# PSUM access ordering and PE row layout in the token mixer: attention-head evacuation, score matmuls, PEER score banks

A Trainium2 kernel in raw Bass, reviewed for correctness before it was run.

## The reference

~~~python
import math
import jax, jax.numpy as jnp
from jax import lax
import numpy as np
D_MODEL = 1024
BATCH = 1
SEQ = 256
DEPTH = 2
HEAD_DIM = 64
FOX_HEADS = 4
SB_HEADS = 4
MLA_HEADS = 4
MLA_Q_RANK = 256
MLA_KV_RANK = 128
MLA_NOPE_DIM = 64
MLA_ROPE_DIM = 32
MLA_V_DIM = 128
ROPE_THETA = 10000.0
BLOCK_Q = 128
FOX_W = FOX_HEADS * HEAD_DIM
SB_W = SB_HEADS * HEAD_DIM
MLA_W = MLA_HEADS * MLA_V_DIM
MIX_W = FOX_W + SB_W + MLA_W
IN_SPLITS = (FOX_W, FOX_W, FOX_W, FOX_HEADS, SB_W, SB_W, SB_W, MLA_Q_RANK, MLA_KV_RANK, MLA_ROPE_DIM)
IN_W = sum(IN_SPLITS)
PEER_HEADS = 8
PEER_NKEYS = 128
PEER_EXPERTS = PEER_NKEYS * PEER_NKEYS
PEER_QDIM = 128
PEER_TOPK = 16
TOKEN_CHUNK = 128
PLE_DIM = 256
EPS = 1e-6
kernel_name = "hymba_fox_stickbreak_mla_peer_trunk"
def rms_norm(x, g):
    xf = x.astype(jnp.float32)
    y = xf * lax.rsqrt(jnp.mean(xf * xf, axis=-1, keepdims=True) + EPS)
    return (y * g.astype(jnp.float32)).astype(x.dtype)
def apply_rope(x, pos):
    half = MLA_ROPE_DIM // 2
    inv_freq = ROPE_THETA ** (-jnp.arange(half, dtype=jnp.float32) / half)
    ang = pos.astype(jnp.float32)[..., None] * inv_freq
    ang = ang.reshape(ang.shape[:2] + (1,) * (x.ndim - 3) + (half,))
    cos, sin = jnp.cos(ang), jnp.sin(ang)
    xf = x.astype(jnp.float32)
    x1, x2 = xf[..., :half], xf[..., half:]
    return jnp.concatenate([x1 * cos - x2 * sin, x1 * sin + x2 * cos], axis=-1).astype(x.dtype)
def _split_heads(t, n_heads):
    b, s, _ = t.shape
    return t.reshape(b, s, n_heads, -1).transpose(0, 2, 1, 3)
def _merge_blocks(out):
    nb, b, h, bq, d = out.shape
    return out.transpose(1, 0, 3, 2, 4).reshape(b, nb * bq, h * d)
def causal_softmax_attention(q, k, v, scale, cum_log_f=None):
    s_len = q.shape[2]
    kpos = jnp.arange(s_len)
    def block(i):
        start = i * BLOCK_Q
        qb = lax.dynamic_slice_in_dim(q, start, BLOCK_Q, axis=2)
        qpos = start + jnp.arange(BLOCK_Q)
        logits = jnp.einsum('bhqd,bhkd->bhqk', qb, k, preferred_element_type=jnp.float32) * scale
        if cum_log_f is not None:
            fq = lax.dynamic_slice_in_dim(cum_log_f, start, BLOCK_Q, axis=2)
            logits = logits + fq[..., :, None] - cum_log_f[..., None, :]
        logits = jnp.where(kpos[None, :] <= qpos[:, None], logits, -jnp.inf)
        w = jax.nn.softmax(logits, axis=-1)
        return jnp.einsum('bhqk,bhkd->bhqd', w.astype(v.dtype), v)
    return _merge_blocks(lax.map(block, jnp.arange(s_len // BLOCK_Q)))
def stick_breaking_attention(q, k, v):
    s_len = q.shape[2]
    kpos = jnp.arange(s_len)
    scale = HEAD_DIM ** -0.5
    def block(i):
        start = i * BLOCK_Q
        qb = lax.dynamic_slice_in_dim(q, start, BLOCK_Q, axis=2)
        qpos = start + jnp.arange(BLOCK_Q)
        z = jnp.einsum('bhqd,bhkd->bhqk', qb, k, preferred_element_type=jnp.float32) * scale
        strict = kpos[None, :] < qpos[:, None]
        log_beta = jax.nn.log_sigmoid(z)
        log_one_minus = jnp.where(strict, jax.nn.log_sigmoid(-z), 0.0)
        rest = lax.cumsum(log_one_minus, axis=3, reverse=True) - log_one_minus
        w = jnp.where(strict, jnp.exp(log_beta + rest), 0.0)
        return jnp.einsum('bhqk,bhkd->bhqd', w.astype(v.dtype), v)
    return _merge_blocks(lax.map(block, jnp.arange(s_len // BLOCK_Q)))
def mla_attention(c_q, c_kv, k_rope, pos, q_norm_g, w_uq, kv_norm_g, w_ukv):
    b, s, _ = c_q.shape
    q = (rms_norm(c_q, q_norm_g) @ w_uq).reshape(b, s, MLA_HEADS, MLA_NOPE_DIM + MLA_ROPE_DIM)
    q_nope, q_rot = q[..., :MLA_NOPE_DIM], q[..., MLA_NOPE_DIM:]
    q_rot = apply_rope(q_rot, pos)
    kv = (rms_norm(c_kv, kv_norm_g) @ w_ukv).reshape(b, s, MLA_HEADS, MLA_NOPE_DIM + MLA_V_DIM)
    k_nope, v = kv[..., :MLA_NOPE_DIM], kv[..., MLA_NOPE_DIM:]
    k_rot = jnp.broadcast_to(apply_rope(k_rope, pos)[:, :, None, :], (b, s, MLA_HEADS, MLA_ROPE_DIM))
    q_full = jnp.concatenate([q_nope, q_rot], axis=-1).transpose(0, 2, 1, 3)
    k_full = jnp.concatenate([k_nope, k_rot], axis=-1).transpose(0, 2, 1, 3)
    v = v.transpose(0, 2, 1, 3)
    return causal_softmax_attention(q_full, k_full, v, (MLA_NOPE_DIM + MLA_ROPE_DIM) ** -0.5)
def token_mixer(h, pos, w_in, b_forget, q_norm_g, w_uq, kv_norm_g, w_ukv, out_norm_g, w_o):
    proj = h @ w_in
    offsets = [int(o) for o in np.cumsum(IN_SPLITS)[:-1]]
    fq, fk, fv, f_logit, sq, sk, sv, c_q, c_kv, k_rope = jnp.split(proj, offsets, axis=-1)
    log_f = jax.nn.log_sigmoid(f_logit.astype(jnp.float32) + b_forget.astype(jnp.float32))
    cum_log_f = jnp.cumsum(log_f, axis=1).transpose(0, 2, 1)
    y_fox = causal_softmax_attention(_split_heads(fq, FOX_HEADS), _split_heads(fk, FOX_HEADS),
                                     _split_heads(fv, FOX_HEADS), HEAD_DIM ** -0.5, cum_log_f)
    y_sb = stick_breaking_attention(_split_heads(sq, SB_HEADS), _split_heads(sk, SB_HEADS),
                                    _split_heads(sv, SB_HEADS))
    y_mla = mla_attention(c_q, c_kv, k_rope, pos, q_norm_g, w_uq, kv_norm_g, w_ukv)
    g_fox, g_sb, g_mla = jnp.split(out_norm_g, [FOX_W, FOX_W + SB_W])
    y = jnp.concatenate([rms_norm(y_fox, g_fox), rms_norm(y_sb, g_sb), rms_norm(y_mla, g_mla)], axis=-1)
    return y @ w_o
def peer_ffn(h, w_query, sub_keys, expert_u, expert_v):
    b, s, d = h.shape
    n_chunks = (b * s) // TOKEN_CHUNK
    half = PEER_QDIM // 2
    def chunk(xc):
        c = xc.shape[0]
        q = (xc @ w_query).reshape(c, PEER_HEADS, 2, half)
        scores = jnp.einsum('chpd,hpnd->chpn', q, sub_keys, preferred_element_type=jnp.float32)
        s1, i1 = lax.top_k(scores[:, :, 0], PEER_TOPK)
        s2, i2 = lax.top_k(scores[:, :, 1], PEER_TOPK)
        cand_s = (s1[..., :, None] + s2[..., None, :]).reshape(c, PEER_HEADS, PEER_TOPK * PEER_TOPK)
        cand_id = (i1[..., :, None] * PEER_NKEYS + i2[..., None, :]).reshape(c, PEER_HEADS, PEER_TOPK * PEER_TOPK)
        top_s, top_j = lax.top_k(cand_s, PEER_TOPK)
        ids = jnp.take_along_axis(cand_id, top_j, axis=-1)
        gate = jax.nn.softmax(top_s, axis=-1)
        u = expert_u[ids]
        pre = jnp.einsum('chkd,cd->chk', u, xc, preferred_element_type=jnp.float32)
        act = gate * jax.nn.gelu(pre, approximate=False)
        return jnp.einsum('chk,chkd->cd', act.astype(expert_v.dtype), expert_v[ids])
    out = lax.map(chunk, h.reshape(n_chunks, TOKEN_CHUNK, d))
    return out.reshape(b, s, d)
def per_layer_embedding(h, p_i, w_ple, ple_norm_g, w_ple_gate):
    gate = jax.nn.sigmoid((rms_norm(h, ple_norm_g) @ w_ple_gate).astype(jnp.float32))
    return (gate * (p_i @ w_ple).astype(jnp.float32)).astype(h.dtype)
def setup_inputs(seed: int = 0) -> dict:
    key = jax.random.key(seed)
    ks = jax.random.split(key, 24)
    f32 = jnp.float32
    def normal(k, shape, scale):
        return jax.random.normal(k, shape, f32) * scale
    def gain(k, shape):
        return 1.0 + 0.02 * jax.random.normal(k, shape, f32)
    return {
        "x": normal(ks[0], (BATCH, SEQ, D_MODEL), 1.0),
        "p": normal(ks[1], (DEPTH, BATCH, SEQ, PLE_DIM), 1.0),
        "positions": jnp.broadcast_to(jnp.arange(SEQ, dtype=jnp.int32), (BATCH, SEQ)),
        "norm_mix_g": gain(ks[2], (DEPTH, D_MODEL)),
        "w_in": normal(ks[3], (DEPTH, D_MODEL, IN_W), D_MODEL ** -0.5),
        "b_forget": jax.random.uniform(ks[4], (DEPTH, FOX_HEADS), f32, 1.0, 5.0),
        "mla_q_norm_g": gain(ks[5], (DEPTH, MLA_Q_RANK)),
        "w_uq": normal(ks[6], (DEPTH, MLA_Q_RANK, MLA_HEADS * (MLA_NOPE_DIM + MLA_ROPE_DIM)), MLA_Q_RANK ** -0.5),
        "mla_kv_norm_g": gain(ks[7], (DEPTH, MLA_KV_RANK)),
        "w_ukv": normal(ks[8], (DEPTH, MLA_KV_RANK, MLA_HEADS * (MLA_NOPE_DIM + MLA_V_DIM)), MLA_KV_RANK ** -0.5),
        "mix_out_norm_g": gain(ks[9], (DEPTH, MIX_W)),
        "w_o": normal(ks[10], (DEPTH, MIX_W, D_MODEL), MIX_W ** -0.5),
        "norm_ffn_g": gain(ks[11], (DEPTH, D_MODEL)),
        "peer_w_query": normal(ks[12], (DEPTH, D_MODEL, PEER_HEADS * PEER_QDIM), D_MODEL ** -0.5),
        "peer_sub_keys": normal(ks[13], (DEPTH, PEER_HEADS, 2, PEER_NKEYS, PEER_QDIM // 2), (PEER_QDIM // 2) ** -0.5),
        "peer_u": normal(ks[14], (DEPTH, PEER_EXPERTS, D_MODEL), D_MODEL ** -0.5),
        "peer_v": normal(ks[15], (DEPTH, PEER_EXPERTS, D_MODEL), PEER_HEADS ** -0.5),
        "w_ple": normal(ks[16], (DEPTH, PLE_DIM, D_MODEL), PLE_DIM ** -0.5),
        "ple_norm_g": gain(ks[17], (DEPTH, D_MODEL)),
        "w_ple_gate": normal(ks[18], (DEPTH, D_MODEL, D_MODEL), D_MODEL ** -0.5),
        "final_norm_g": gain(ks[19], (D_MODEL,)),
    }
def reference(x, p, positions, norm_mix_g, w_in, b_forget, mla_q_norm_g, w_uq, mla_kv_norm_g, w_ukv,
              mix_out_norm_g, w_o, norm_ffn_g, peer_w_query, peer_sub_keys, peer_u, peer_v,
              w_ple, ple_norm_g, w_ple_gate, final_norm_g):
    h = x
    for i in range(DEPTH):
        h = h + token_mixer(rms_norm(h, norm_mix_g[i]), positions, w_in[i], b_forget[i],
                            mla_q_norm_g[i], w_uq[i], mla_kv_norm_g[i], w_ukv[i],
                            mix_out_norm_g[i], w_o[i])
        h = h + peer_ffn(rms_norm(h, norm_ffn_g[i]), peer_w_query[i], peer_sub_keys[i], peer_u[i], peer_v[i])
        h = h + per_layer_embedding(h, p[i], w_ple[i], ple_norm_g[i], w_ple_gate[i])
    return rms_norm(h, final_norm_g)
_drawn_inputs = setup_inputs
def setup_inputs(seed=0):
    import zlib
    import numpy as np
    out = dict(_drawn_inputs(seed))
    spreads = {}
    factors = {'mla_q_norm_g': 2.987, 'ple_norm_g': 24.427, 'final_norm_g': 8.086}
    for name, (base, spread) in spreads.items():
        noise = np.random.default_rng([zlib.crc32(name.encode()), seed]).standard_normal(out[name].shape)
        drawn = base * np.exp(spread * noise) if base else spread * noise
        out[name] = __import__('jax').numpy.asarray(drawn.astype(out[name].dtype))
    for name, factor in factors.items():
        out[name] = (out[name] * factor).astype(out[name].dtype)
    return out
~~~

## The kernel before

This version failed with a data race:

~~~text
PsumBankConflict: PSUM bank conflict (core 0): Activation READ(bank4) and the earlier DVE READ(bank4) both use PSUM bank 6, partitions 0-31, and nothing orders them: the earlier instruction is DVE instruction #33 and engine Activation is only synchronized with DVE instructions through #32. Two engines may not access one 2048-byte PSUM bank within the same 32-partition quadrant at the same time, reads included and whether or not their bytes overlap (here partitions 0-127 on DVE and 0-127 on Activation): the bank is one single-ported RAM per partition and the hardware does not arbitrate. On trn2 the NEFF runs to completion and NRT reports TRAINIUM_NC_ERROR_TYPE_PSUM_COLLISION (NRT_EXEC_COMPLETED_WITH_ERR, code 1004), a colliding read can return corrupted data and a colliding Activation or DVE write is mostly dropped; measured for every pairing of a PE write, an Activation read or write and a DVE read or write in one block, clean across quadrants and across banks. Order the two with a semaphore wait, or put them on different banks. (neuron-cc's scheduler fences such pairs, in a pass concourse does not run; Tile serializes the accesses to each PSUM bank.)
Prior Instruction I-6875 : DVE TensorTensor wait:S[weight_used]>=8 out=[dt.float32@zf_set:[[12, 128], [1, 4]]] in=[dt.float32@bank4_set+256:[[512, 128], [1, 4]], dt.float32@fb_set:[[8, 128], [1, 4]]] op=AluOpType.add  update:S[dve_done]++1
[cut]
~~~

Parts that the change does not touch are left out, as marked.

~~~python
from contextlib import ExitStack
import numpy as np
import concourse.bass as bass
from concourse import mybir
ALU = mybir.AluOpType
ACT = mybir.ActivationFunctionType
AX_X = mybir.AxisListType.X
F32 = mybir.dt.float32
I32 = mybir.dt.int32
U32 = mybir.dt.uint32
P = 128
D = 1024
KT = D // P
SEQ, TILES, DEPTH = 256, 2, 2
STEPS = DEPTH * TILES
HEADS, HD = 4, 64
NOPE, ROPE, VD = 64, 32, 128
QK = NOPE + ROPE
QR, KVR = 256, 128
FOX_SCALE, MLA_SCALE = HD ** -0.5, QK ** -0.5
IN_W = 3 * 256 + 4 + 3 * 256 + QR + KVR + ROPE
EPS = 1e-6
PH, NKEY, TOPK = 8, 128, 16
EXPERTS = NKEY * NKEY
PAIRS = PH * TOPK
RING, GROUP = 8, 4
GROUPS = PAIRS // GROUP
WRING, WSLOT = 4, 2048
NEG = -1e30
HALF = ROPE // 2
C_ID, C_LE, C_GT, C_ONE, C_CAUSAL, C_STRICT, C_SEL, C_FREQ, C_IOTA = 0, 128, 256, 384, 512, 640, 768, 1280, 1296
C_W = 1312
G_MIX, G_Q, G_KV, G_OUT, G_PLE, G_W = 0, 8, 10, 11, 19, 27
MIX_LOADS = [("in", k) for k in range(KT)] + [("latent", 0)] + [("out", k) for k in range(KT // 2)] + \
            [("query", k) for k in range(KT // 2)] + [("keys", 0)]
EMBED_LOADS = [("ple", 0)] + [("gate", k) for k in range(KT // 2)]
def layer_tile(s):
    return s // TILES, s % TILES
def weight_order():
    order = [(kind, k, 0) for kind, k in MIX_LOADS]
    for w in range(STEPS):
        if w >= 1:
            order += [(kind, k, w - 1) for kind, k in EMBED_LOADS]
        if w + 1 < STEPS:
            order += [(kind, k, w + 1) for kind, k in MIX_LOADS]
    return order + [(kind, k, STEPS - 1) for kind, k in EMBED_LOADS]
class Shares:
    def __init__(self, stream, step, turns):
# ... lines 49 to 58 left out
MIX_TURNS, EMBED_TURNS = 25, 3
def window_turns(w):
    n = (EMBED_TURNS if w >= 1 else 0) + (MIX_TURNS if w + 1 < STEPS else 0)
    return n + 1
def share_out(stream, step, a, b):
    if a % 2 and a < b:
# ... lines 65 to 72 left out
class Stream:
    def __init__(self, eng, body):
        self.eng, self.body = eng, body
    def group(self, step, i, half):
        self.body(step, i, half)
    def loop(self, step, lo, hi):
        with self.eng.Fori(lo, hi) as i:
            for half in range(2):
                self.body(step, i, half)
    def __call__(self, step, a, b):
        share_out(self, step, a, b)
# ... lines 84 to 98 left out
def trunk(nc, x, p_t, pos, gains, forget_b, ffn_g, final_g, w_in, w_latent, w_out, w_query, keys,
          rows, w_ple, w_gate, consts, out):
    with ExitStack() as ctx:
        def sb(name, shape, dt=F32):
            return ctx.enter_context(nc.sbuf_tensor(name, shape, dt))
        def sem(name):
            return ctx.enter_context(nc.semaphore(name))
# ... lines 106 to 113 left out
        wb = sb("wb", [P, 2048])
        cst = sb("cst", [P, C_W])
        gn = sb("gn", [P, DEPTH, G_W])
        fb = sb("fb", [P, DEPTH, HEADS])
        gffn = sb("gffn", [P, DEPTH, D])
        gfin = sb("gfin", [P, D])
        pT = sb("pT", [P, DEPTH * 2, SEQ])
        posi = sb("posi", [P, TILES], I32)
        posf = sb("posf", [P, TILES])
        ang = sb("ang", [P, TILES, HALF])
        turns_n = sb("turns_n", [P, TILES, HALF])
        sin = sb("sin", [P, TILES, HALF])
        cos = sb("cos", [P, TILES, HALF])
        qTf = sb("qTf", [P, 2, P])
        kTf = sb("kTf", [P, 2, SEQ])
        qTs = sb("qTs", [P, 2, P])
        kTs = sb("kTs", [P, 2, SEQ])
        vf = sb("vf", [P, TILES, 256])
        vs = sb("vs", [P, TILES, 256])
        qTm = sb("qTm", [P, HEADS, P])
        kTm = sb("kTm", [P, HEADS, SEQ])
        vm = sb("vm", [P, TILES, HEADS, VD])
        zf = sb("zf", [P, 3, HEADS])
        logf = sb("logf", [P, TILES, HEADS])
        F8 = sb("F8", [P, HEADS])
        FT = sb("FT", [HEADS, SEQ])
        lat = sb("lat", [P, QR + KVR])
        latT = sb("latT", [P, 3, P])
        qf = sb("qf", [P, HEADS, QK])
        kf = sb("kf", [P, HEADS, QK])
        rot = sb("rot", [P, HEADS + 1, ROPE])
        rot_p = sb("rot_p", [P, 4, HEADS + 1, HALF])
        rotated = sb("rotated", [P, HEADS + 1, ROPE])
        peak = sb("peak", [P, 2, HEADS])
        den = sb("den", [P, 2, HEADS])
        ssq = sb("ssq", [P, 3])
        inv = sb("inv", [P, 4, 3])
        top_v = sb("top_v", [P, 2 * PH, TOPK])
# ... lines 152 to 165 left out
        acc = ctx.enter_context(nc.psum_tensor("acc", [P, 2, 512], F32))
        bank = [ctx.enter_context(nc.psum_tensor(f"bank{i}", [P, 512], F32)) for i in range(6)]
        ident = cst[:, C_ID:C_ID + P]
        tri_le = cst[:, C_LE:C_LE + P]
        tri_gt = cst[:, C_GT:C_GT + P]
        ones = cst[:, C_ONE:C_ONE + P]
        causal = cst[:, C_CAUSAL:C_CAUSAL + P]
        strict = cst[:, C_STRICT:C_STRICT + P]
        iota = cst[:, C_IOTA:C_IOTA + TOPK]
        fox_s = wa[:, 0:1024].rearrange("p (h k) -> p h k", h=HEADS)
        probsT = wa[:, 1024:2048].rearrange("p (t c) -> p t c", t=2)
        soft = wa[:, 0:1024].rearrange("p (t c) -> p t c", t=2)
        logb = wb[:, 0:1024].rearrange("p (t c) -> p t c", t=2)
        lom = wb[:, 1024:2048].rearrange("p (t c) -> p t c", t=2)
        mla_s = wb[:, 0:1024].rearrange("p (h k) -> p h k", h=HEADS)
        gate_s = wb[:, 0:1024]
        queryT = y[:, :].rearrange("p (h c) -> p h c", h=PH)
        score_bank = [bank[0], bank[1], bank[4], bank[5]]
        def score(hp):
            return score_bank[hp // 4][:, hp % 4 * P:hp % 4 * P + P]
        consts_in = sem("consts_in")
        late_in = sem("late_in")
        weight_in = [sem(f"weight_in{i}") for i in range(WRING)]
        weight_used = sem("weight_used")
        row_in = [sem(f"row_in{i}") for i in range(RING)]
        dotted = sem("dotted")
        gelued = sem("gelued")
        weighted = sem("weighted")
        diag_ready = sem("diag_ready")
        row_used = sem("row_used")
        acc_init = sem("acc_init")
        acc_read = sem("acc_read")
        ids_ready = sem("ids_ready")
        gate_ready = sem("gate_ready")
        dve_done = sem("dve_done")
        act_done = sem("act_done")
        angles_ready = sem("angles_ready")
        trig_ready = sem("trig_ready")
        normed = sem("normed")
        turned = sem("turned")
        hT_ready = sem("hT_ready")
        heads_ready = sem("heads_ready")
        forget_in = sem("forget_in")
        forget_ln = sem("forget_ln")
        logf_ready = sem("logf_ready")
        cum_ready = sem("cum_ready")
        latT_ready = sem("latT_ready")
        latent_copied = sem("latent_copied")
        rotated_ready = sem("rotated_ready")
        full_turned = sem("full_turned")
        full_ready = sem("full_ready")
        scored = sem("scored")
        peak_ready = sem("peak_ready")
        probs_ready = sem("probs_ready")
        probs_turned = sem("probs_turned")
        probsT_ready = sem("probsT_ready")
        stick_scored = sem("stick_scored")
# ... lines 223 to 239 left out
        def waiter(eng):
            seen = {}
            def next_of(s, n=1):
                seen[s.name] = seen.get(s.name, 0) + n
                eng.wait_ge(s, seen[s.name])
            return next_of
        @block.sync
        def _(sp):
            for dst, src in ((h[:, 0, :], x[0:P, :]), (cst[:], consts), (gn[:], gains),
                             (fb[:], forget_b.partition_broadcast(P)), (posi[:], pos)):
                sp.dma_start(dst, src).then_inc(consts_in, 16)
            source = {
                "in": lambda l, k: w_in[l, k * P:(k + 1) * P, :],
# ... lines 253 to 259 left out
            for n, (kind, k, s) in enumerate(order):
# ... lines 261 to 263 left out
                if len(src.shape) == 3:
                    dst = wring[:, n % WRING, :].rearrange("p (a n) -> p a n", a=2)
                else:
                    dst = wring[:, n % WRING, 0:src.shape[1]]
                sp.dma_start(dst, src).then_inc(weight_in[n % WRING], 16)
                if n == WRING - 1:
                    for dst, src in ((h[:, 1, :], x[P:2 * P, :]), (gffn[:], ffn_g.partition_broadcast(P)),
                                     (gfin[:], final_g.partition_broadcast(P)),
                                     (pT[:], p_t.rearrange("(a p) s -> p a s", p=P))):
                        sp.dma_start(dst, src).then_inc(late_in, 16)
            for t in range(TILES):
                sp.wait_ge(result_ready, t + 1)
# ... lines 276 to 290 left out
        def _(pe):
            next_of = waiter(pe)
            used = [0]
            def weights():
                n = used[0]
                pe.wait_ge(weight_in[n % WRING], 16 * (n // WRING + 1))
                return wring[:, n % WRING, :]
            def release(last):
                used[0] += 1
                last.then_inc(weight_used, 1)
            def experts(step, i, half):
                for j in range(half * GROUP, half * GROUP + GROUP):
                    pe.wait_ge(diag_ready, step * PAIRS + i * RING + j + 1)
                    for c in range(2):
                        last = pe.matmul(acc[:, c, :], diag[:, j, :], ring[:, j, D + c * 512:D + c * 512 + 512],
                                         start=False, stop=True, skip_group_check=True)
                    last.then_inc(row_used, 1)
            def begin(w):
                if w == STEPS:
                    return
                if w >= 1:
                    pe.wait_ge(acc_read, 2 * w)
                for c in range(2):
                    pe.matmul(acc[:, c, :], ident, h[:, w % 2, c * 512:c * 512 + 512],
                              start=True, stop=True, skip_group_check=True)
            def turn_rows(src):
                for k in range(KT):
                    last = pe.transpose(bank[k // 4][:, k % 4 * P:k % 4 * P + P], src[:, k * P:(k + 1) * P], ident)
                last.then_inc(turned, 1)
            def rows_times(wide, banks, slabs, turn):
                for k in range(slabs // 2):
                    w = weights()
                    for a in range(2):
                        for c in range(2):
                            last = pe.matmul(banks[c][:, :], wide(2 * k + a), w[:, a * D + c * 512:a * D + c * 512 + 512],
                                             start=(k == 0 and a == 0), stop=(2 * k + a == slabs - 1),
                                             skip_group_check=True)
                    release(last)
                    if slabs == KT and k == 1:
                        turn()
                return last
            def head_scores(s, qT, kT, width, fox):
                l, t = layer_tile(s)
                for kt in range(t + 1):
                    for hd in range(HEADS):
                        o = bank[kt][:, hd * P:(hd + 1) * P]
                        keys_at = slice(kt * P, (kt + 1) * P)
                        if fox:
                            b = hd % 2 * HD
                            pe.matmul(o, qT[b:b + HD, hd // 2, :], kT[b:b + HD, hd // 2, keys_at], start=True, stop=False)
                            last = pe.matmul(o, cst[0:HEADS, C_SEL + hd * P:C_SEL + (hd + 1) * P], FT[:, keys_at],
                                             start=False, stop=True)
                        else:
                            last = pe.matmul(o, qT[0:width, hd, :], kT[0:width, hd, keys_at], start=True, stop=True)
                last.then_inc(scored, 1)
            def turn_probs(s, src):
                l, t = layer_tile(s)
                next_of(probs_ready, HEADS)
                for kt in range(t + 1):
                    for hd in range(HEADS):
                        last = pe.transpose(bank[2 + kt][:, hd * P:(hd + 1) * P], src[:, hd, kt * P:(kt + 1) * P], ident)
                last.then_inc(probs_turned, 1)
            def weigh(s, dst, src, v, width):
                l, t = layer_tile(s)
                for hd in range(HEADS):
                    for kt in range(t + 1):
                        last = pe.matmul(dst[:, hd * width:(hd + 1) * width], src[:, kt, hd * P:(hd + 1) * P],
                                         v(kt, hd), start=(kt == 0), stop=(kt == t))
                last.then_inc(attended, 1)
            def mix(s, turn):
# ... lines 361 to 367 left out
                for k in range(KT):
                    w = weights()
                    a, z = k == 0, k == KT - 1
                    for i, (b, col) in enumerate([(b, c) for b in (2, 3) for c in range(4)]):
                        c0 = (0 if b == 2 else 772) + col * P
                        pe.matmul(bank[b][:, col * P:(col + 1) * P], w[:, c0:c0 + P], hT[:, k, :],
                                  start=(a and col == 0), stop=z, skip_group_check=True)
                    pe.matmul(bank[4][:, 0:260], hT[:, k, :], w[:, 512:772], start=a, stop=z, skip_group_check=True)
                    pe.matmul(bank[4][:, 260:420], hT[:, k, :], w[:, 1796:1956], start=False, stop=z, skip_group_check=True)
                    last = pe.matmul(bank[5][:, :], hT[:, k, :], w[:, 1284:1796], start=a, stop=z, skip_group_check=True)
                    release(last)
                    if k % 2 and k < KT - 1:
                        turn()
                turn()
                next_of(logf_ready)
                pe.matmul(bank[0][:, 0:HEADS], tri_le, logf[:, t, :], start=True, stop=(t == 0))
                if t:
                    pe.matmul(bank[0][:, 0:HEADS], ones, logf[:, 0, :], start=False, stop=True)
                pe.matmul(bank[0][0:HEADS, P:2 * P], logf[:, t, :], tri_le, start=True, stop=(t == 0))
                if t:
                    pe.matmul(bank[0][0:HEADS, P:2 * P], logf[:, 0, :], ones, start=False, stop=True)
                next_of(normed)
                for k in range(3):
                    last = pe.transpose(bank[1][:, k * P:(k + 1) * P], lat[:, k * P:(k + 1) * P], ident)
                last.then_inc(cum_ready, 1)
                turn()
                next_of(latT_ready)
                next_of(heads_ready, 6)
                w = weights()
                for k in range(2):
                    pe.matmul(bank[2][:, 0:384], latT[:, k, :], w[:, k * 384:(k + 1) * 384], start=(k == 0), stop=(k == 1))
                for c in range(2):
                    last = pe.matmul(bank[3 + c][:, 0:384], latT[:, 2, :], w[:, 768 + c * 384:768 + (c + 1) * 384],
                                     start=True, stop=True)
                release(last)
                turn()
                head_scores(s, qTf, kTf, HD, True)
                next_of(rotated_ready)
                next_of(latent_copied, 5)
                for b, src in ((4, qf), (5, kf)):
                    for hd in range(HEADS):
                        last = pe.transpose(bank[b][0:QK, hd * P:(hd + 1) * P], src[:, hd, :], ident)
                last.then_inc(full_turned, 1)
                turn()
                turn_probs(s, fox_s)
                for kt in range(t + 1):
                    for hd in range(HEADS):
                        b = hd % 2 * HD
                        last = pe.matmul(bank[kt][:, hd * P:(hd + 1) * P], kTs[b:b + HD, hd // 2, kt * P:(kt + 1) * P],
                                         qTs[b:b + HD, hd // 2, :], start=True, stop=True)
                last.then_inc(stick_scored, 1)
                turn()
                next_of(probsT_ready, t + 1)
                next_of(full_ready, 2)
                weigh(s, bank[4], probsT, lambda kt, hd: vf[:, kt, hd * HD:(hd + 1) * HD], HD)
                next_of(lom_ready)
                for kt in range(t + 1):
                    last = pe.matmul(bank[2 + kt][:, :], tri_gt, lom[:, kt, :], start=True, stop=(kt == t))
                    for later in range(kt + 1, t + 1):
                        last = pe.matmul(bank[2 + kt][:, :], ones, lom[:, later, :], start=False, stop=(later == t))
                last.then_inc(rest_ready, 1)
                turn()
                head_scores(s, qTm, kTm, QK, False)
                next_of(stick_ready)
                weigh(s, bank[4][:, 256:512], soft, lambda kt, hd: vs[:, kt, hd * HD:(hd + 1) * HD], HD)
                turn()
                turn_probs(s, mla_s)
                turn()
                next_of(probsT_ready, t + 1)
                weigh(s, bank[5], probsT, lambda kt, hd: vm[:, kt, hd, :], VD)
                turn()
                next_of(normed)
# ... lines 440 to 448 left out
                for k in range(KT // 2):
                    w = weights()
                    for a in range(2):
                        for hd in range(PH):
                            last = pe.matmul(bank[2 + hd // 4][:, hd % 4 * P:hd % 4 * P + P],
                                             w[:, a * D + hd * P:a * D + (hd + 1) * P], hT[:, 2 * k + a, :],
                                             start=(k == 0 and a == 0 and hd % 4 == 0),
                                             stop=(k == KT // 2 - 1 and a == 1), skip_group_check=True)
                    release(last)
                    if k == 1:
# ... lines 459 to 461 left out
                w = weights()
                for hp in range(2 * PH):
                    b = hp % 2 * 64
                    last = pe.matmul(score(hp), queryT[b:b + 64, hp // 2, :], w[b:b + 64, hp // 2 * P:(hp // 2 + 1) * P],
                                     start=True, stop=True)
                release(last)
                for _ in range(6):
# ... lines 469 to 482 left out
        def _(act):
            next_of = waiter(act)
            def experts(step, i, half):
                j0 = half * GROUP
                cols = bass.ds(i * RING + j0, GROUP)
                act.wait_ge(dotted, step * PAIRS + i * RING + j0 + GROUP)
                act.activation(gel[:, j0:j0 + GROUP], pre[:, j0:j0 + GROUP], ACT.Gelu).then_inc(gelued, 1)
                act.wait_ge(gelued, step * GROUPS + 2 * i + half + 1)
                for j in range(j0, j0 + GROUP):
                    last = act.activation(act_w[:, j:j + 1], gate[:, step % 2, bass.ds(i * RING + j, 1)], ACT.Copy,
                                          scale=gel[:, j:j + 1])
                last.then_inc(weighted, 1)
                act.wait_ge(weighted, step * GROUPS + 2 * i + half + 1)
                for j in range(j0, j0 + GROUP):
                    act.activation(diag[:, j, :], ident, ACT.Copy, scale=act_w[:, j:j + 1]).then_inc(diag_ready, 1)
            def begin(w):
                if w < STEPS:
                    act.wait_ge(gate_ready, w + 1)
            def exps(s, src, slot, scale):
                l, t = layer_tile(s)
                next_of(peak_ready)
                for hd in range(HEADS):
                    act.activation(src[:, hd, 0:(t + 1) * P], src[:, hd, 0:(t + 1) * P], ACT.Exp,
                                   bias=peak[:, slot, hd:hd + 1], scale=scale,
                                   accum_out=den[:, slot, hd:hd + 1]).then_inc(probs_ready, 1)
            def copy_probsT(s):
                l, t = layer_tile(s)
                next_of(probs_turned)
                for kt in range(t + 1):
                    act.activation(probsT[:, kt, :], bank[2 + kt][:, :], ACT.Copy).then_inc(probsT_ready, 1)
            def mix(s, turn):
                l, t = layer_tile(s)
                here = slice(t * P, (t + 1) * P)
                if s == 0:
                    act.wait_ge(angles_ready, 2)
                    act.activation(sin[:], ang[:], ACT.Sin).then_inc(trig_ready, 1)
                    act.activation(cos[:], turns_n[:], ACT.Sin).then_inc(trig_ready, 1)
                turn()
                for _ in range(4):
                    turn()
                wait_products(act, "in", s)
                for dst, src in ((qTf[:], bank[2][:, 0:256].rearrange("p (g c) -> p g c", g=2)),
                                 (kTf[:, :, here], bank[2][:, 256:512].rearrange("p (g c) -> p g c", g=2)),
                                 (qTs[:], bank[3][:, 0:256].rearrange("p (g c) -> p g c", g=2)),
                                 (kTs[:, :, here], bank[3][:, 256:512].rearrange("p (g c) -> p g c", g=2)),
                                 (vf[:, t, :], bank[4][:, 0:256]), (vs[:, t, :], bank[5][:, 0:256])):
                    act.activation(dst, src, ACT.Copy).then_inc(heads_ready, 1)
                next_of(forget_in)
                act.activation(zf[:, 2, :], zf[:, 1, :], ACT.Exp, scale=-1.0).then_inc(act_done, 1)
                next_of(act_done)
                act.activation(zf[:, 2, :], zf[:, 2, :], ACT.Ln, bias=1.0).then_inc(forget_ln, 1)
                turn()
                turn()
                wait_products(act, "latent", s)
                q3 = bank[2][:, 0:384].rearrange("p (h c) -> p h c", h=HEADS)
                act.activation(qf[:, :, 0:NOPE], q3[:, :, 0:NOPE], ACT.Copy).then_inc(latent_copied, 1)
                for c in range(2):
                    kv = bank[3 + c][:, 0:384].rearrange("p (h c) -> p h c", h=2)
                    act.activation(kf[:, 2 * c:2 * c + 2, 0:NOPE], kv[:, :, 0:NOPE], ACT.Copy).then_inc(latent_copied, 1)
                    act.activation(vm[:, t, 2 * c:2 * c + 2, :], kv[:, :, NOPE:NOPE + VD], ACT.Copy).then_inc(latent_copied, 1)
                turn()
                exps(s, fox_s, 0, FOX_SCALE)
                next_of(full_turned)
                act.activation(qTm[0:QK, :, :], bank[4][0:QK, :].rearrange("p (h c) -> p h c", h=HEADS),
                               ACT.Copy).then_inc(full_ready, 1)
                act.activation(kTm[0:QK, :, here], bank[5][0:QK, :].rearrange("p (h c) -> p h c", h=HEADS),
                               ACT.Copy).then_inc(full_ready, 1)
                turn()
                copy_probsT(s)
# ... lines 552 to 576 left out
                for c in range(2):
                    act.activation(queryT[:, 4 * c:4 * c + 4, :], bank[2 + c][:, :].rearrange("p (h c) -> p h c", h=4),
                                   ACT.Copy).then_inc(query_ready, 1)
                turn()
                turn()
# ... lines 582 to 594 left out
        def _(dve):
            next_of = waiter(dve)
            def link(ins):
                ins.then_inc(dve_done, 1)
                next_of(dve_done)
            def experts(step, i, half):
                for j in range(half * GROUP, half * GROUP + GROUP):
                    dve.wait_ge(row_in[j], (step * (PAIRS // RING) + i + 1) * 16)
                    u = ring[:, j, 0:D]
# ... lines 604 to 623 left out
            def copy_hT(gain):
                next_of(turned)
                for c in range(2):
# ... lines 627 to 632 left out
                    ins.then_inc(hT_ready, 1)
            def peaks(s, dst, slot, scale, fox):
                l, t = layer_tile(s)
                next_of(scored)
                for kt in range(t + 1):
                    src = bank[kt][:, :].rearrange("p (h k) -> p h k", h=HEADS)
                    o = dst[:, :, kt * P:(kt + 1) * P]
                    mask = causal.unsqueeze(1).broadcast_to([P, HEADS, P])
                    if fox:
# ... lines 642 to 646 left out
                    else:
                        link(dve.tensor_copy(o, src))
                link(dve.tensor_reduce(peak[:, slot, :], dst[:, :, 0:(t + 1) * P], AX_X, ALU.max))
                dve.tensor_scalar(peak[:, slot, :], peak[:, slot, :], -scale, None, ALU.mult).then_inc(peak_ready, 1)
            def normalised(dst, src, slot, width):
                next_of(probs_ready, HEADS)
                link(dve.reciprocal(den[:, slot, :], den[:, slot, :]))
                link(dve.tensor_tensor(dst, src.rearrange("p (h c) -> p h c", h=HEADS),
                                       den[:, slot, :].unsqueeze(2).broadcast_to([P, HEADS, width]), ALU.mult))
            def angles():
                link(dve.tensor_copy(posf[:], posi[:]))
                for t in range(TILES):
                    link(dve.tensor_scalar(ang[:, t, :], cst[:, C_FREQ:C_FREQ + HALF], posf[:, t:t + 1], None, ALU.mult))
                magic = 1.5 * 2.0 ** 23
                link(dve.tensor_scalar(turns_n[:], ang[:], float(1 / (2 * np.pi)), magic, ALU.mult, ALU.add))
# ... lines 662 to 668 left out
                                                  in1=ang[:].rearrange("p t c -> p (t c)"), op0=ALU.mult, op1=ALU.add))
                lim = 3.1415925
                link(dve.tensor_scalar(ang[:], ang[:], lim, -lim, ALU.min, ALU.max))
                a2, n2 = ang[:].rearrange("p t c -> p (t c)"), turns_n[:].rearrange("p t c -> p (t c)")
                dve.scalar_tensor_tensor(out=n2, in0=a2, scalar=-1.0, in1=a2, op0=ALU.mult,
                                         op1=ALU.max).then_inc(angles_ready, 1)
                dve.wait_ge(angles_ready, 1)
                dve.tensor_scalar(n2, n2, -1.0, float(np.pi / 2), ALU.mult, ALU.add).then_inc(angles_ready, 1)
            def mix(s, turn):
                l, t = layer_tile(s)
                here = slice(t * P, (t + 1) * P)
                if s == 0:
                    dve.wait_ge(consts_in, 80)
                    angles()
                if s == 1:
                    dve.wait_ge(late_in, 64)
                norm_rows(h[:, t, :])
                turn()
                copy_hT(gn[:, l, G_MIX:G_MIX + KT])
                for _ in range(4):
                    turn()
                wait_products(dve, "in", s)
                z = zf[:, 0, :]
                link(dve.tensor_tensor(z, bank[4][:, 256:260], fb[:, l, :], ALU.add))
                dve.scalar_tensor_tensor(out=zf[:, 1, :], in0=z, scalar=-1.0, in1=z, op0=ALU.mult,
                                         op1=ALU.max).then_inc(forget_in, 1)
                link(dve.tensor_copy(lat[:, 0:QR], bank[5][:, 256:512]))
                link(dve.tensor_copy(lat[:, QR:], bank[4][:, 260:388]))
                link(dve.tensor_copy(rot[:, HEADS, :], bank[4][:, 388:420]))
                next_of(forget_ln)
                dve.scalar_tensor_tensor(out=logf[:, t, :], in0=z, scalar=0.0, in1=zf[:, 2, :], op0=ALU.min,
                                         op1=ALU.subtract).then_inc(logf_ready, 1)
                squares(lat[:, 0:QR], 0, wa[:, 0:QR])
                squares(lat[:, QR:], 1, wa[:, QR:QR + KVR])
                rsqrt([QR, KVR])
                link(dve.tensor_scalar(lat[:, 0:QR], lat[:, 0:QR], inv[:, 1, 0:1], None, ALU.mult))
                dve.tensor_scalar(lat[:, QR:], lat[:, QR:], inv[:, 1, 1:2], None, ALU.mult).then_inc(normed, 1)
                turn()
                next_of(cum_ready)
                link(dve.tensor_scalar(F8[:], bank[0][:, 0:HEADS], 1.0 / FOX_SCALE, None, ALU.mult))
                link(dve.tensor_copy(FT[:, here], bank[0][0:HEADS, P:2 * P]))
                dve.tensor_tensor(latT[:], bank[1][:, 0:384].rearrange("p (k c) -> p k c", k=3),
                                  gn[:, l, G_Q:G_Q + 3].unsqueeze(2).broadcast_to([P, 3, P]),
                                  ALU.mult).then_inc(latT_ready, 1)
                turn()
                wait_products(dve, "latent", s)
                q3 = bank[2][:, 0:384].rearrange("p (h c) -> p h c", h=HEADS)
                link(dve.tensor_copy(rot[:, 0:HEADS, :], q3[:, :, NOPE:QK]))
                if s == 0:
                    dve.wait_ge(trig_ready, 2)
                x1, x2 = rot[:, :, 0:HALF], rot[:, :, HALF:ROPE]
                c_, s_ = (a[:, t, :].unsqueeze(1).broadcast_to([P, HEADS + 1, HALF]) for a in (cos, sin))
                for i, (a, b) in enumerate(((x1, c_), (x2, s_), (x1, s_), (x2, c_))):
                    ins = dve.tensor_tensor(rot_p[:, i], a, b, ALU.mult)
                    link(ins)
                link(dve.tensor_tensor(rotated[:, :, 0:HALF], rot_p[:, 0], rot_p[:, 1], ALU.subtract))
                link(dve.tensor_tensor(rotated[:, :, HALF:ROPE], rot_p[:, 2], rot_p[:, 3], ALU.add))
                link(dve.tensor_copy(qf[:, :, NOPE:QK], rotated[:, 0:HEADS, :]))
                dve.tensor_copy(kf[:, :, NOPE:QK],
                                rotated[:, HEADS:HEADS + 1, :].broadcast_to([P, HEADS, ROPE])).then_inc(rotated_ready, 1)
                turn()
                peaks(s, fox_s, 0, FOX_SCALE, True)
                turn()
                next_of(soft_ready, t + 1)
# ... lines 733 to 745 left out
                next_of(attended)
                normalised(y[:, 0:256].rearrange("p (h c) -> p h c", h=HEADS), bank[4][:, 0:256], 0, HD)
                next_of(rest_ready)
                for kt in range(t + 1):
# ... lines 750 to 758 left out
                link(dve.tensor_copy(y[:, 256:512], bank[4][:, 256:512]))
                peaks(s, mla_s, 1, MLA_SCALE, False)
                turn()
                turn()
# ... lines 763 to 811 left out
            def choose(s, turn):
# ... lines 813 to 816 left out
                link(dve.tensor_copy(top_f[:], top_i[:]))
                pairs = wa[:].rearrange("p (h a b) -> p h a b", h=PH, a=TOPK)
                first = top_v[:].rearrange("p (h two) a -> p h two a", two=2)[:, :, 0, :]
                second = top_v[:].rearrange("p (h two) a -> p h two a", two=2)[:, :, 1, :]
                link(dve.tensor_tensor(pairs, first.unsqueeze(3).broadcast_to([P, PH, TOPK, TOPK]),
                                       second.unsqueeze(2).broadcast_to([P, PH, TOPK, TOPK]), ALU.add))
                top16(PH, best_v, best_i, lambda i: wa[:, i * 256:(i + 1) * 256],
# ... lines 824 to 830 left out
                turn()
                for half, work in ((0, wa), (1, wb)):
                    w4 = work[:].rearrange("p (h k a) -> p h k a", h=PH, k=TOPK)
                    names = top_f[:].rearrange("p (h two) a -> p h two a", two=2)[:, :, half, :]
                    iota4 = iota.unsqueeze(1).broadcast_to([P, PAIRS, TOPK]).rearrange("p (h k) a -> p h k a", h=PH)
                    link(dve.tensor_tensor(w4, part_f[:, half].unsqueeze(3).broadcast_to([P, PH, TOPK, TOPK]), iota4,
                                           ALU.is_equal))
                    link(dve.tensor_tensor(w4, w4, names.unsqueeze(2).broadcast_to([P, PH, TOPK, TOPK]), ALU.mult))
                    link(dve.tensor_reduce(part_id[:, half], w4, AX_X, ALU.add))
                    turn()
                a, b = (part_id[:, i].rearrange("p h k -> p (h k)") for i in range(2))
# ... lines 842 to 849 left out
            def begin(w):
                if w == 0:
                    return
                dve.wait_ge(row_used, w * PAIRS)
                for c in range(2):
# ... lines 855 to 869 left out
            def finish(t):
                dst = (y, rows_n)[t]
                squares(h[:, t, :], 0, dst[:, :])
                rsqrt([D])
                dve.scalar_tensor_tensor(out=dst[:, :], in0=h[:, t, :], scalar=inv[:, 1, 0:1], in1=gfin[:],
                                         op0=ALU.mult, op1=ALU.mult).then_inc(result_ready, 1)
            walk(Stream(dve, experts), mix, embed, finish, begin)
def constants():
# ... lines 878 to 884 left out
    c[:, C_STRICT:C_STRICT + P] = i[:, None] < i[None, :]
    for hd in range(HEADS):
        c[hd, C_SEL + hd * P:C_SEL + (hd + 1) * P] = -1.0 / FOX_SCALE
    c[:, C_FREQ:C_FREQ + HALF] = np.float32(10000.0) ** (-np.arange(HALF, dtype=np.float32) / np.float32(HALF))
    c[:, C_IOTA:C_IOTA + TOPK] = np.arange(TOPK)
    return c
def kernel(x, p, positions, norm_mix_g, w_in, b_forget, mla_q_norm_g, w_uq, mla_kv_norm_g, w_ukv,
# ... lines 892 to 921 left out
    for name, a in arrays.items():
        a = np.ascontiguousarray(a)
        feed["in_" + name] = a
        aps[name] = nc.dram_tensor("in_" + name, a.shape, mybir.dt.from_np(a.dtype), kind="ExternalInput").ap()
    out = nc.dram_tensor("out", (SEQ, D), F32, kind="ExternalOutput").ap()
# ... lines 927 to 930 left out
~~~

## The change

The change removes the places where two engines, or two PE row tiles, could use one PSUM bank at the same time. ACT copies the value columns of banks 4 and 5 only after DVE has taken the gate and latent columns, and DVE alone now drains the MLA query bank. The query heads are stored zero-padded to 128 partitions so that the fox and stick-breaking score matmuls use the full array height. The PEER half-keys are placed so that each 64-row half writes its own pair of banks.

~~~diff
--- before.py
+++ after.py
@@ -123,11 +123,11 @@
         ang = sb("ang", [P, TILES, HALF])
         turns_n = sb("turns_n", [P, TILES, HALF])
         sin = sb("sin", [P, TILES, HALF])
         cos = sb("cos", [P, TILES, HALF])
-        qTf = sb("qTf", [P, 2, P])
+        qTf = sb("qTf", [P, HEADS, P])
         kTf = sb("kTf", [P, 2, SEQ])
-        qTs = sb("qTs", [P, 2, P])
+        qTs = sb("qTs", [P, HEADS, P])
         kTs = sb("kTs", [P, 2, SEQ])
         vf = sb("vf", [P, TILES, 256])
         vs = sb("vs", [P, TILES, 256])
         qTm = sb("qTm", [P, HEADS, P])
@@ -135,9 +135,9 @@
         vm = sb("vm", [P, TILES, HEADS, VD])
         zf = sb("zf", [P, 3, HEADS])
         logf = sb("logf", [P, TILES, HEADS])
         F8 = sb("F8", [P, HEADS])
-        FT = sb("FT", [HEADS, SEQ])
+        FT = sb("FT", [P, SEQ])
         lat = sb("lat", [P, QR + KVR])
         latT = sb("latT", [P, 3, P])
         qf = sb("qf", [P, HEADS, QK])
         kf = sb("kf", [P, HEADS, QK])
@@ -179,11 +179,11 @@
         lom = wb[:, 1024:2048].rearrange("p (t c) -> p t c", t=2)
         mla_s = wb[:, 0:1024].rearrange("p (h k) -> p h k", h=HEADS)
         gate_s = wb[:, 0:1024]
         queryT = y[:, :].rearrange("p (h c) -> p h c", h=PH)
-        score_bank = [bank[0], bank[1], bank[4], bank[5]]
         def score(hp):
-            return score_bank[hp // 4][:, hp % 4 * P:hp % 4 * P + P]
+            hd, half = divmod(hp, 2)
+            return bank[4 * half + hd // 4][:, hd % 4 * P:hd % 4 * P + P]
         consts_in = sem("consts_in")
         late_in = sem("late_in")
         weight_in = [sem(f"weight_in{i}") for i in range(WRING)]
         weight_used = sem("weight_used")
@@ -198,16 +198,18 @@
         ids_ready = sem("ids_ready")
         gate_ready = sem("gate_ready")
         dve_done = sem("dve_done")
         act_done = sem("act_done")
+        zeroed = sem("zeroed")
         angles_ready = sem("angles_ready")
         trig_ready = sem("trig_ready")
         normed = sem("normed")
         turned = sem("turned")
         hT_ready = sem("hT_ready")
         heads_ready = sem("heads_ready")
         forget_in = sem("forget_in")
         forget_ln = sem("forget_ln")
+        latents_left = sem("latents_left")
         logf_ready = sem("logf_ready")
         cum_ready = sem("cum_ready")
         latT_ready = sem("latT_ready")
         latent_copied = sem("latent_copied")
@@ -335,11 +337,10 @@
                     for hd in range(HEADS):
                         o = bank[kt][:, hd * P:(hd + 1) * P]
                         keys_at = slice(kt * P, (kt + 1) * P)
                         if fox:
-                            b = hd % 2 * HD
-                            pe.matmul(o, qT[b:b + HD, hd // 2, :], kT[b:b + HD, hd // 2, keys_at], start=True, stop=False)
-                            last = pe.matmul(o, cst[0:HEADS, C_SEL + hd * P:C_SEL + (hd + 1) * P], FT[:, keys_at],
+                            pe.matmul(o, qT[:, hd, :], kT[:, hd // 2, keys_at], start=True, stop=False)
+                            last = pe.matmul(o, cst[:, C_SEL + hd * P:C_SEL + (hd + 1) * P], FT[:, keys_at],
                                              start=False, stop=True)
                         else:
                             last = pe.matmul(o, qT[0:width, hd, :], kT[0:width, hd, keys_at], start=True, stop=True)
                 last.then_inc(scored, 1)
@@ -391,9 +392,9 @@
                     last = pe.transpose(bank[1][:, k * P:(k + 1) * P], lat[:, k * P:(k + 1) * P], ident)
                 last.then_inc(cum_ready, 1)
                 turn()
                 next_of(latT_ready)
-                next_of(heads_ready, 6)
+                next_of(heads_ready, 8)
                 w = weights()
                 for k in range(2):
                     pe.matmul(bank[2][:, 0:384], latT[:, k, :], w[:, k * 384:(k + 1) * 384], start=(k == 0), stop=(k == 1))
                 for c in range(2):
@@ -402,20 +403,19 @@
                 release(last)
                 turn()
                 head_scores(s, qTf, kTf, HD, True)
                 next_of(rotated_ready)
-                next_of(latent_copied, 5)
+                next_of(latent_copied, 4)
                 for b, src in ((4, qf), (5, kf)):
                     for hd in range(HEADS):
                         last = pe.transpose(bank[b][0:QK, hd * P:(hd + 1) * P], src[:, hd, :], ident)
                 last.then_inc(full_turned, 1)
                 turn()
                 turn_probs(s, fox_s)
                 for kt in range(t + 1):
-                    for hd in range(HEADS):
-                        b = hd % 2 * HD
-                        last = pe.matmul(bank[kt][:, hd * P:(hd + 1) * P], kTs[b:b + HD, hd // 2, kt * P:(kt + 1) * P],
-                                         qTs[b:b + HD, hd // 2, :], start=True, stop=True)
+                    for pair in range(HEADS // 2):
+                        last = pe.matmul(bank[kt][:, pair * 2 * P:(pair + 1) * 2 * P], kTs[:, pair, kt * P:(kt + 1) * P],
+                                         qTs[:, 2 * pair:2 * pair + 2, :], start=True, stop=True)
                 last.then_inc(stick_scored, 1)
                 turn()
                 next_of(probsT_ready, t + 1)
                 next_of(full_ready, 2)
@@ -519,24 +519,29 @@
                     act.activation(cos[:], turns_n[:], ACT.Sin).then_inc(trig_ready, 1)
                 turn()
                 for _ in range(4):
                     turn()
+                if s == 0:
+                    act.wait_ge(zeroed, 3)
                 wait_products(act, "in", s)
-                for dst, src in ((qTf[:], bank[2][:, 0:256].rearrange("p (g c) -> p g c", g=2)),
-                                 (kTf[:, :, here], bank[2][:, 256:512].rearrange("p (g c) -> p g c", g=2)),
-                                 (qTs[:], bank[3][:, 0:256].rearrange("p (g c) -> p g c", g=2)),
-                                 (kTs[:, :, here], bank[3][:, 256:512].rearrange("p (g c) -> p g c", g=2)),
-                                 (vf[:, t, :], bank[4][:, 0:256]), (vs[:, t, :], bank[5][:, 0:256])):
-                    act.activation(dst, src, ACT.Copy).then_inc(heads_ready, 1)
+                for b, qT, kT in ((bank[2], qTf, kTf), (bank[3], qTs, kTs)):
+                    q2 = b[:, 0:256].rearrange("p (g c) -> p g c", g=2)
+                    pairs = qT[:].rearrange("p (g two) c -> p g two c", two=2)
+                    for half in range(2):
+                        r = slice(half * HD, (half + 1) * HD)
+                        act.activation(pairs[r, :, half, :], q2[r, :, :], ACT.Copy).then_inc(heads_ready, 1)
+                    act.activation(kT[:, :, here], b[:, 256:512].rearrange("p (g c) -> p g c", g=2),
+                                   ACT.Copy).then_inc(heads_ready, 1)
                 next_of(forget_in)
                 act.activation(zf[:, 2, :], zf[:, 1, :], ACT.Exp, scale=-1.0).then_inc(act_done, 1)
                 next_of(act_done)
                 act.activation(zf[:, 2, :], zf[:, 2, :], ACT.Ln, bias=1.0).then_inc(forget_ln, 1)
+                next_of(latents_left)
+                for dst, src in ((vf[:, t, :], bank[4][:, 0:256]), (vs[:, t, :], bank[5][:, 0:256])):
+                    act.activation(dst, src, ACT.Copy).then_inc(heads_ready, 1)
                 turn()
                 turn()
                 wait_products(act, "latent", s)
-                q3 = bank[2][:, 0:384].rearrange("p (h c) -> p h c", h=HEADS)
-                act.activation(qf[:, :, 0:NOPE], q3[:, :, 0:NOPE], ACT.Copy).then_inc(latent_copied, 1)
                 for c in range(2):
                     kv = bank[3 + c][:, 0:384].rearrange("p (h c) -> p h c", h=2)
                     act.activation(kf[:, 2 * c:2 * c + 2, 0:NOPE], kv[:, :, 0:NOPE], ACT.Copy).then_inc(latent_copied, 1)
                     act.activation(vm[:, t, 2 * c:2 * c + 2, :], kv[:, :, NOPE:NOPE + VD], ACT.Copy).then_inc(latent_copied, 1)
@@ -677,8 +682,11 @@
             def mix(s, turn):
                 l, t = layer_tile(s)
                 here = slice(t * P, (t + 1) * P)
                 if s == 0:
+                    for a in (qTf, qTs, FT):
+                        dve.memset(a[:], 0.0).then_inc(zeroed, 1)
+                    dve.wait_ge(zeroed, 3)
                     dve.wait_ge(consts_in, 80)
                     angles()
                 if s == 1:
                     dve.wait_ge(late_in, 64)
@@ -693,9 +701,10 @@
                 dve.scalar_tensor_tensor(out=zf[:, 1, :], in0=z, scalar=-1.0, in1=z, op0=ALU.mult,
                                          op1=ALU.max).then_inc(forget_in, 1)
                 link(dve.tensor_copy(lat[:, 0:QR], bank[5][:, 256:512]))
                 link(dve.tensor_copy(lat[:, QR:], bank[4][:, 260:388]))
-                link(dve.tensor_copy(rot[:, HEADS, :], bank[4][:, 388:420]))
+                dve.tensor_copy(rot[:, HEADS, :], bank[4][:, 388:420]).then_inc(latents_left, 1)
+                next_of(latents_left)
                 next_of(forget_ln)
                 dve.scalar_tensor_tensor(out=logf[:, t, :], in0=z, scalar=0.0, in1=zf[:, 2, :], op0=ALU.min,
                                          op1=ALU.subtract).then_inc(logf_ready, 1)
                 squares(lat[:, 0:QR], 0, wa[:, 0:QR])
@@ -705,16 +714,17 @@
                 dve.tensor_scalar(lat[:, QR:], lat[:, QR:], inv[:, 1, 1:2], None, ALU.mult).then_inc(normed, 1)
                 turn()
                 next_of(cum_ready)
                 link(dve.tensor_scalar(F8[:], bank[0][:, 0:HEADS], 1.0 / FOX_SCALE, None, ALU.mult))
-                link(dve.tensor_copy(FT[:, here], bank[0][0:HEADS, P:2 * P]))
+                link(dve.tensor_copy(FT[0:HEADS, here], bank[0][0:HEADS, P:2 * P]))
                 dve.tensor_tensor(latT[:], bank[1][:, 0:384].rearrange("p (k c) -> p k c", k=3),
                                   gn[:, l, G_Q:G_Q + 3].unsqueeze(2).broadcast_to([P, 3, P]),
                                   ALU.mult).then_inc(latT_ready, 1)
                 turn()
                 wait_products(dve, "latent", s)
                 q3 = bank[2][:, 0:384].rearrange("p (h c) -> p h c", h=HEADS)
                 link(dve.tensor_copy(rot[:, 0:HEADS, :], q3[:, :, NOPE:QK]))
+                link(dve.tensor_copy(qf[:, :, 0:NOPE], q3[:, :, 0:NOPE]))
                 if s == 0:
                     dve.wait_ge(trig_ready, 2)
                 x1, x2 = rot[:, :, 0:HALF], rot[:, :, HALF:ROPE]
                 c_, s_ = (a[:, t, :].unsqueeze(1).broadcast_to([P, HEADS + 1, HALF]) for a in (cos, sin))
~~~

## The check

The check is the build for the chip, then a run in the instruction-level simulator with its race detector on. The run must end, and the outputs must be finite and agree with the reference within bounds. The ways it can end:

A. it passes
B. a data race: two accesses to the same memory (SBUF, PSUM or DRAM) that nothing orders, a PSUM bank conflict among them
C. a semaphore race: a wait that different increments can meet, or an increment or clear that is not ordered with a wait and can change what the wait sees
D. deadlock or hang: instructions wait on each other for ever, whether the build finds the cycle, the simulator stops, or the run times out
E. NaN or inf turns up in an output or on the way
F. wrong values: finite, but they differ from the reference by more than the check allows
G. a read of memory that was never written or still holds another tile's data, or an access out of bounds
H. the build refuses the kernel: no space, an operand or instruction that the hardware rules do not allow, or a check of the builder such as low-precision accumulation
I. the chip stops the program with an error

## The review, before the run

**Banks 4 and 5 after the input projection.** This is where the earlier run stopped.
- DVE reads `bank[4][:, 256:260]`, `bank[5][:, 256:512]`, `bank[4][:, 260:388]` and `bank[4][:, 388:420]`. The first three are linked, and the last increments `latents_left`.
- ACT reads `bank[4][:, 0:256]` and `bank[5][:, 0:256]` only after `next_of(latents_left)`. DVE does not touch banks 4 or 5 again until PE has rewritten them.
- Before that point ACT reads only banks 2 and 3, which DVE leaves alone.

**Bank 2 after the latent projection.** Both `rot` and `qf` are now copied by DVE with `link`. ACT reads only `bank[3 + c]`, so no bank has two readers.

**Counts.**
- `heads_ready`: two halves plus one kT copy, for two banks, is 6. With `vf` and `vs` it is 8, and PE waits for 8.
- `latent_copied`: two copies for each of two `c` is 4, and PE waits for 4. The moved `qf` copy is covered by `rotated_ready`, which DVE raises after it.
- `latents_left`: one per step, waited for once by ACT and once by DVE.
- `zeroed`: three DVE increments, with both waits for 3.

**Deadlock.** DVE raises `latents_left` before `next_of(forget_ln)`. ACT produces `forget_ln` before it waits on `latents_left`. Both engines have made five `turn()` calls by then and no turn was moved, so no cycle forms with the expert stream.

**PE overwriting banks.**
- Latent products wait on `latT_ready` and on 8 `heads_ready`, which cover every reader of banks 2 to 5.
- The transposes into banks 4 and 5, and then 2 and 3, wait on `rotated_ready` and `latent_copied`.
- Stick scores reuse banks 0 and 1 through the chain `peak_ready`, `probs_ready`, PE.
- `weigh` into bank 4 waits on `full_ready`.

**Row tiles.** The Trainium skill's PSUM page says two row tiles may not write one bank and quadrant together. Fox scores, the forget term and stick scores now use K=128. MLA uses rows 0:96 only. In `score(hp)`, even `hp` (rows 0:64) goes to banks 0 and 1, and odd `hp` (rows 64:128) to banks 4 and 5. All 16 slots are distinct.

**Layout.** `pairs[r, :, half, :]` puts head 2g in rows 0:64 of slot 2g, and head 2g+1 in rows 64:128 of slot 2g+1. The other half stays zero. `kT[:, hd // 2, keys_at]` therefore contributes one head only. The stick product over `qTs[:, 2 * pair:2 * pair + 2, :]` yields 256 columns in the old `hd * P` order.

**Uninitialised reads.** `qTf`, `qTs` and `FT` are cleared before use. ACT waits for that clear, and PE is ordered behind the `FT` copy by `latT_ready`. Rows 4 to 127 of C_SEL must be zero. The assignments fill only `c[hd, ...]`, so a zeroed array is implied but not shown.

**Builder.** The stick matmul has a 3-D moving operand and a 2-D output of equal size (256). That is well formed unless the builder insists on equal shapes. SBUF grows by 2 KiB per partition, because `FT` costs the same bytes at 4 or 128 partitions. A rough count with guessed hidden buffers gives about 203 KiB against the 208 KiB on the skill's SBUF page, so it is tight.

**Numerics.** Only exact zeros are added to the sums.

**Least trust.** The unshown parts deserve the least: the stick-breaking softplus, where ACT and DVE both work on banks 0 and 1, and the embed step. The earlier run stopped before reaching them, so the softplus rests on `soft_ready`, `lom_ready` and `stick_ready` being raised after the last PSUM read. The visible waits, such as `next_of(soft_ready, t + 1)`, fit that.

Chances: A 66%, B 16%, C 2%, D 2%, E 1%, F 5%, G 2%, H 5%, I 1%.

Forecast: A

## The result

The version passed the check.

## Why

**The failure before, and its cure.** The earlier message names a DVE read of `bank4_set+256` with `fb_set`, waiting on `weight_used>=8`, against an Activation read of bank4. Eight is the number of "in" loads of the first step, so the pair is DVE's `bank[4][:, 256:260]` and ACT's copy of `bank[4][:, 0:256]`. Their columns differ, but the bank is the same.

DVE now reads banks 5 and 4 through linked copies, and the last read ends in `.then_inc(latents_left, 1)`. ACT runs `next_of(latents_left)` before it copies `vf` and `vs`. Because the earlier DVE reads are linked, one increment covers them all.

The order of the two forget semaphores is safe. DVE raises `latents_left` before `next_of(forget_ln)`, and ACT raises `forget_ln` before `next_of(latents_left)`.

**Bank 2 after the latent product.** In the old code DVE copied `rot` from `q3` while ACT copied `qf` from the same bank, and both waited only for the product. The earlier run stopped before this point, so that conflict is not run. Now DVE makes both copies and ACT reads only `bank[3 + c]`.

**Counts.**
- `heads_ready` rises by 2 × (2 + 1) + 2 = 8 per step, and PE waits for 8. Left at 6, PE could have written the latent product into bank 4 while ACT still copied `vf`. In the first step no other wait shown covers that copy.
- `latent_copied` rises by 2 × 2 = 4, and PE waits for 4. Left at 5, PE would have stalled ahead of the transposes that raise `full_turned`. ACT's fifth increment lies in the next step, behind `next_of(full_turned)`, so the two would have waited for ever. Both slips are not run.

**Zero padding.** `pairs[r, :, half, :]` writes one 64-row half of each query slot, and the memset leaves the other half zero. In `kT[:, hd // 2, keys_at]` the other head's rows are finite and meet those zeros.

In the forget term, rows 4 to 127 of `FT` are zero, so the matching rows of `cst` need only be finite. Without the memset, those rows of `FT` would never have been written, and the simulator fills such memory with NaN. `act.wait_ge(zeroed, 3)` keeps ACT behind the clear, and `dve.wait_ge(zeroed, 3)` keeps the `FT` copy behind it.

**Stick scores.** `qTs[:, 2 * pair:2 * pair + 2, :]` fills 256 columns from `pair * 2 * P`, which is the old `hd * P` order. Banks 0 and 1 are free by then, because `turn_probs` waits for `probs_ready`, which follows `peak_ready` and so DVE's last read.

**PEER scores.** Even `hp` uses rows 0:64 and banks 0 and 1; odd `hp` uses rows 64:128 and banks 4 and 5. That gives sixteen distinct slots, and the two row halves share no bank.

**Not settled.** No run shows that the row-tile layout needed changing, since the old version stopped at an earlier point. The softplus stage, the embed step and most of `constants()` are left out above. The pass shows that they met this check, but not by which lines.

## On a chip

The Trainium skill's PSUM page says that two PE row tiles writing one bank and quadrant at the same time raise the collision error, or at small widths give silently wrong sums. The score code shown avoids this, but no run above shows whether the simulator checks that rule, so for the lines left out the pass may say nothing about it. This rests on that page and the code; no chip run is shown.

## The review in hindsight

The forecast was right. What decided it was taking each bank through its readers in turn: `latents_left` behind linked DVE reads for banks 4 and 5, and one reader for bank 2. The counts of 8 and 4, set against the waits, closed the two likeliest slips.

One step was wrong, without effect on the outcome: "Rows 4 to 127 of C_SEL must be zero." The contraction multiplies those rows by rows 4 to 127 of `FT`. These are cleared by the memset and written by no other line shown, because the copy goes to `FT[0:HEADS, here]`. Finite constants are enough in rows 4 to 127, so the zeros there, which the review found implied but not shown, were not needed for the values.

The space worry used guessed buffer sizes; the build settled it. Naming the parts left out as least trusted was fair, since nothing visible could close them.

## What to carry to other kernels

When a PSUM conflict between two readers is reported, look for every other bank that two engines drain after the same wait, because the run stops at the first one. When copies move between engines or split in two, recount each semaphore's increments per step and check every wait on it. When a matmul is padded to full height, check that one operand is zero in the padding and that the other is written and finite.
